# A change to a kernel

A Trainium2 kernel in Tile. Each change is traced through the code before it is run; then its result is given, and at the end why.

## The inputs

From the reference program:

~~~python
D_MODEL = 1024
BATCH = 1
SEQ = 512
DEPTH = 2
HEAD_DIM = 64
A_Q_HEADS = 8
A_KV_HEADS = 2
A_BLOCK = 128
WINDOW = 128
ROPE_THETA = 10000.0
B_HEADS = 8
GRID_W = 64
NA_MAX_KH = 8
NA_KW = 16
NA_QBLOCK_W = 16
NA_SPAN_W = 2 * NA_KW
A_Q_DIM = A_Q_HEADS * HEAD_DIM
A_KV_DIM = A_KV_HEADS * HEAD_DIM
B_DIM = B_HEADS * HEAD_DIM
ATTN_IN = A_Q_DIM + 2 * A_KV_DIM + 3 * B_DIM
ATTN_OUT = A_Q_DIM + B_DIM
SSM_D_INNER = 2 * D_MODEL
SSM_HEAD_DIM = 64
SSM_HEADS = SSM_D_INNER // SSM_HEAD_DIM
SSM_GROUPS = 8
SSM_STATE = 128
SSM_CONV = 5
SSM_CHUNK = 128
SSM_CONV_DIM = SSM_D_INNER + 2 * SSM_GROUPS * SSM_STATE
SSM_IN = SSM_D_INNER + SSM_CONV_DIM + 2 * SSM_HEADS
D_FF = 4 * D_MODEL
DN_ALPHA = (2 * DEPTH) ** 0.25
DN_BETA = (8 * DEPTH) ** -0.25
LN_EPS = 1e-5
RMS_EPS = 1e-5
NEG_INF = -1e30
N_ATTN_LAYERS = (DEPTH + 1) // 2
N_SSM_LAYERS = DEPTH // 2
kernel_name = "hybrid_window_natten_ssd_encoder"
_drawn_inputs = setup_inputs
def setup_inputs(seed: int = 0) -> dict:
    key = jax.random.key(seed)
    ks = jax.random.split(key, 20)
    f32 = jnp.float32
    nrm = lambda k, shp, sc: jax.random.normal(k, shp, f32) * sc
    dt0 = jnp.exp(jax.random.uniform(ks[9], (N_SSM_LAYERS, 2 * SSM_HEADS), f32,
                                     jnp.log(1e-3), jnp.log(1e-1)))
    return {
        "x": nrm(ks[0], (BATCH, SEQ, D_MODEL), 1.0),
        "attn_w_in": nrm(ks[1], (N_ATTN_LAYERS, D_MODEL, ATTN_IN), D_MODEL ** -0.5),
        "attn_sink": nrm(ks[2], (N_ATTN_LAYERS, A_Q_HEADS), 1.0),
        "attn_rpb": nrm(ks[3], (N_ATTN_LAYERS, B_HEADS, 2 * NA_MAX_KH - 1, 2 * NA_KW - 1), 0.1),
        "attn_w_out": nrm(ks[4], (N_ATTN_LAYERS, ATTN_OUT, D_MODEL), ATTN_OUT ** -0.5 * DN_BETA),
        "ssm_w_in": nrm(ks[5], (N_SSM_LAYERS, D_MODEL, SSM_IN), D_MODEL ** -0.5),
        "ssm_conv_w": nrm(ks[6], (N_SSM_LAYERS, SSM_CONV, SSM_CONV_DIM), SSM_CONV ** -0.5),
        "ssm_conv_b": nrm(ks[7], (N_SSM_LAYERS, SSM_CONV_DIM), 0.02),
        "ssm_dt_bias": dt0 + jnp.log(-jnp.expm1(-dt0)),
        "ssm_A_log": jnp.log(jax.random.uniform(ks[10], (N_SSM_LAYERS, 2, SSM_HEADS), f32, 1.0, 16.0)),
        "ssm_D": 1.0 + nrm(ks[11], (N_SSM_LAYERS, SSM_HEADS), 0.05),
        "ssm_norm_w": 1.0 + nrm(ks[12], (N_SSM_LAYERS, SSM_D_INNER), 0.05),
        "ssm_w_out": nrm(ks[13], (N_SSM_LAYERS, SSM_D_INNER, D_MODEL), SSM_D_INNER ** -0.5 * DN_BETA),
        "mlp_w1": nrm(ks[14], (DEPTH, D_MODEL, D_FF), D_MODEL ** -0.5),
        "mlp_w2": nrm(ks[15], (DEPTH, D_FF, D_MODEL), D_FF ** -0.5 * DN_BETA),
        "ln1_g": 1.0 + nrm(ks[16], (DEPTH, D_MODEL), 0.05),
        "ln1_b": nrm(ks[17], (DEPTH, D_MODEL), 0.02),
        "ln2_g": 1.0 + nrm(ks[18], (DEPTH, D_MODEL), 0.05),
        "ln2_b": nrm(ks[19], (DEPTH, D_MODEL), 0.02),
    }
def setup_inputs(seed=0):
    import zlib
    import numpy as np
    out = dict(_drawn_inputs(seed))
    spreads = {}
    factors = {'attn_sink': 8.0,
     'attn_rpb': 8.0,
     'ssm_conv_b': 5.224,
     'ssm_D': 6.158,
     'ssm_norm_w': 3.328}
    for name, (base, spread) in spreads.items():
        noise = np.random.default_rng([zlib.crc32(name.encode()), seed]).standard_normal(out[name].shape)
        drawn = base * np.exp(spread * noise) if base else spread * noise
        out[name] = __import__('jax').numpy.asarray(drawn.astype(out[name].dtype))
    for name, factor in factors.items():
        out[name] = (out[name] * factor).astype(out[name].dtype)
    return out
~~~

## The kernel

This version passes the check below. Parts that the changes do not touch are left out, as marked.

~~~python
from contextlib import ExitStack
import numpy as np
import concourse.bass as bass
import concourse.tile as tile
from concourse import mybir
from concourse._compat import with_exitstack
F32 = mybir.dt.float32
F32R = mybir.dt.float32r
AF = mybir.ActivationFunctionType
ALU = mybir.AluOpType
PSUM = bass.MemoryType.PSUM
DRAM = bass.MemoryType.DRAM
P = 128
T = 512
D = 1024
NT = T // P
KD = D // P
NEG = -1.0e30
ALPHA = 4.0 ** 0.25
LN_EPS = 1e-5
RMS_EPS = 1e-5
QSCALE = 0.125
# ... lines 23 to 29 stand in the diff
_INS = [
    "x", "xT", "w_att", "w_vb", "w_ao", "w_dt", "w_ssm", "w_so", "w_m1", "w_m2",
    "rpb", "sink", "ln", "conv_w", "conv_b", "dt_bias", "a_log", "d_skip", "norm_w",
    "c_ident", "c_cos", "c_sin", "c_amask", "c_nmask", "c_trif", "c_trib", "c_dmask",
]
class Weights:
    def __init__(self, nc, pool, sources, ahead, in_order):
# ... lines 37 to 44 left out
        self.at = 0
    def prepare(self, after=(), between=None):
        if self.at >= len(self.sources):
            return
        nc = self.nc
        src = self.sources[self.at]
        wide = self.wide_from <= self.at < self.wide_until and (self.at - self.wide_from) % (4 + self.extra) < self.extra
        pool = self.pools[1 if wide else 0]
        self.at += 1
        n = src.shape[1]
        raw = pool.tile([P, 1024], F32, name="w_raw")
        if self.lent:
            hi, lo = self.lent.pop(0)
        else:
            hi = pool.tile([P, 1024], F32R, name="w_hi")
            lo = pool.tile([P, 1024], F32R, name="w_lo")
        eng = nc.gpsimd if self.at - 1 in ON_POOL else nc.vector
        for cols in (slice(0, n),) if between is None else (slice(0, n // 2), slice(n // 2, n)):
            nc.sync.dma_start(out=raw[:, cols], in_=src[:, cols])
            split = [nc.scalar.activation(hi[:, cols], raw[:, cols], AF.Copy),
                     eng.tensor_tensor(lo[:, cols], raw[:, cols], hi[:, cols].bitcast(F32), op=ALU.subtract)]
            for ins in split:
                for first in after:
                    if first.ins.engine == ins.ins.engine:
                        self.in_order(ins, first)
            if between is not None:
                between()
        self.ready.append((hi, lo))
    def widen(self, pool, extra, n):
        self.extra = extra
        self.pools = [self.pools[0], pool]
        self.wide_from = self.at + 4 - len(self.ready)
        self.wide_until = self.at - len(self.ready) + n
    def pop(self):
        return self.ready.pop(0) if self.ready else self.next()
    def next(self, after=()):
        while len(self.ready) < self.ahead + 1 and self.at < len(self.sources):
            self.prepare(after)
        return self.ready.pop(0)
class Slots:
    def __init__(self, pool):
        self.pool = pool
    def hi(self, dtype=F32R):
        return self.pool.tile([P, KD, T], dtype, name="hi")
    def lo(self, dtype=F32R):
        return self.pool.tile([P, KD, T], dtype, name="lo")
# ... lines 91 to 93 left out
def tile_encoder_trunk(ctx: ExitStack, tc: tile.TileContext, a: dict, out: bass.AP, stop=None):
    nc = tc.nc
    PE, ACT, DVE, POOL = nc.tensor, nc.scalar, nc.vector, nc.gpsimd
    const = ctx.enter_context(tc.tile_pool(name="const", bufs=1))
    slots_a = Slots(ctx.enter_context(tc.tile_pool(name="slots_a", bufs=1)))
    slots_b = Slots(ctx.enter_context(tc.tile_pool(name="slots_b", bufs=1)))
    w_pool = ctx.enter_context(tc.tile_pool(name="w", bufs=4))
# ... lines 101 to 129 left out
    weights = Weights(nc, w_pool, sources, 3, in_order)
# ... lines 131 to 136 left out
    with tc.tile_pool(name="xload", bufs=KD) as xload:
# ... lines 138 to 142 left out
        ks = iter(range(KD))
        weights.prepare(between=lambda: load_x(next(ks)))
# ... lines 145 to 174 left out
    def split3(ps, lhs_h, lhs_l, rhs_h, rhs_l, first, last):
        PE.matmul(ps, lhs_h, rhs_h, start=first, stop=False)
        PE.matmul(ps, lhs_h, rhs_l, start=False, stop=False)
        PE.matmul(ps, lhs_l, rhs_h, start=False, stop=last)
    def project(ps, chunk, xh, xl, cols=slice(0, T), m=P):
        wh = chunk[0][:, :KD * m].rearrange("p (k m) -> p k m", k=KD)
        wl = chunk[1][:, :KD * m].rearrange("p (k m) -> p k m", k=KD)
        for k in range(KD):
            split3(ps[:m, cols], wh[:, k, :], wl[:, k, :], xh[k][:, cols], xl[k][:, cols],
                   k == 0, k == KD - 1)
    def project_steps(ps, chunk, xh, xl):
        for k in range(KD):
            split3(ps, chunk[0][:, k * P:k * P + P], chunk[1][:, k * P:k * P + P], xh[k], xl[k],
                   k == 0, k == KD - 1)
            yield
    def run(steps):
        for _ in steps:
            pass
    def split_out(src, hi, lo):
        ACT.activation(hi, src, AF.Copy)
        return DVE.tensor_tensor(lo, src, hi.bitcast(F32), op=ALU.subtract)
    def sweep_lead(yh, yl, banks, chunks, n, first=0):
        for c in range(first, first + chunks):
            wh, wl = weights.next()
            for kk in range(2):
                k = 2 * c + kk
                while len(yh) <= k:
                    yield
                for t in range(NT):
                    ts = slice(t * P, t * P + P)
                    split3(banks[t], yh[k][:, ts], yl[k][:, ts],
                           wh[:, kk * 512:kk * 512 + 512], wl[:, kk * 512:kk * 512 + 512],
                           k == 0, k == n - 1)
                    yield
    class Main:
        def __init__(self, stack, li, load_from, x_slots, h_slots):
            self.x_slots, self.h_slots = x_slots, h_slots
            self.res_pool = stack.enter_context(tc.tile_pool(name=f"res{li}", bufs=1))
            self.tmp = stack.enter_context(tc.tile_pool(name=f"lntmp{li}", bufs=2))
            self.lnp = stack.enter_context(tc.tile_pool(name=f"lnp{li}", bufs=1))
            self.bank = banks_of(stack, {"b": 2, "t": 2})
            self.res = [self.res_pool.tile([P, D], F32, name=f"res{t}") for t in range(NT)]
            for t in range(NT):
                nc.sync.dma_start(out=self.res[t], in_=load_from[t * P:(t + 1) * P, :])
        def more_weights(self, bufs, n):
            self.w2_ctx = tc.tile_pool(name="w2", bufs=bufs)
            weights.widen(self.w2_ctx.__enter__(), bufs, n)
        def fewer_weights(self):
            self.w2_ctx.__exit__(None, None, None)
        def load_ln(self, row):
            self.g = self.lnp.tile([P, D], F32, name="ln_g")
# ... lines 226 to 232 stand in the diff
                    between()
                cols = slice(hf * 512, hf * 512 + 512)
                lead = n if hf == 0 else n - 8
                if hf == 0 and begun is not None:
                    banks = begun
                else:
                    banks = [mm_bank() if hf == 0 else self.bank("t" if n > 8 and t < 2 else "b") for t in range(NT)]
                    for _ in sweep_lead(yh, yl, banks, lead // 2, n):
                        pass
                tail = [weights.pop() if c else weights.next() for c in range((n - lead) // 2)]
# ... lines 243 to 252 stand in the diff
                    if tail:
                        ts = slice(t * P, t * P + P)
                        for c, (wh, wl) in enumerate(tail):
                            for kk in range(2):
                                k = lead + 2 * c + kk
                                wc = slice(kk * 512, kk * 512 + 512)
                                split3(banks[t], yh[k][:, ts], yl[k][:, ts], wh[:, wc], wl[:, wc],
                                       k == 0, k == n - 1)
                    self.drain(r, banks[t], scale_res)
                    if finish is not None:
                        if t == 0:
                            self.stats = self.lnp.tile([P, NT, 6], F32, name="stats")
                        DVE.bn_stats(self.stats[:, t, :], r)
                    if tail:
                        weights.prepare()
        def drain(self, r, ps, scale_res):
            if scale_res:
# ... lines 270 to 277 stand in the diff
                pieces = 2 if t == NT - 1 and lead == 0 else 1
                w = 512 // pieces
                stats = self.tmp.tile([P, 1 + pieces, 6], F32, name=f"stats{pieces}")
                for p in range(pieces):
# ... lines 282 to 289 stand in the diff
                            wc = slice(kk * 512 + p * w, kk * 512 + p * w + w)
                            split3(ps, yh[k][:, ts], yl[k][:, ts], wh[:, wc], wl[:, wc],
# ... lines 292 to 304 stand in the diff
            neg = self.tmp.tile([P, 1], F32, name="neg")
            ve = self.tmp.tile([P, 1], F32, name="ve")
            DVE.tensor_scalar(ve, mv[:, 1:2], LN_EPS, None, op0=ALU.add)
            DVE.tensor_scalar(neg, mv[:, 0:1], -1.0, None, op0=ALU.mult)
            rstd = self.tmp.tile([P, 1], F32, name="rstd")
            POOL.tensor_tensor(rstd, ve, half, op=ALU.pow)
            halves = [slice(hf * 512, hf * 512 + 512) for hf in range(2)]
            us = [self.tmp.tile([P, 512], F32, name="ln_u") for _ in halves]
            for u, cols in zip(us, halves):
                DVE.scalar_tensor_tensor(u, self.res[t][:, cols], neg, self.g[:, cols],
# ... lines 315 to 322 stand in the diff
        def transpose(self, t):
            ts = slice(t * P, t * P + P)
            for kk in range(KD // 4):
                ks = slice(kk * 4, kk * 4 + 4)
                ps = self.bank("t")
                for j in range(4):
# ... lines 329 to 338 stand in the diff
                for i in range(n):
# ... lines 340 to 345 stand in the diff
        def mlp(self, layer, ends):
            xh, xl = rows_of(self.xT[0]), rows_of(self.xT[1])
            hh, hl = rows_of(self.h_slots.hi()), rows_of(self.h_slots.lo())
            def act(ps, i):
                r = self.tmp.tile([P, T], F32, name="relu")
                s = self.tmp.tile([P, T], F32, name="sq")
                ACT.activation(r, ps, AF.Relu)
                ACT.activation(hh[i], r, AF.Square)
                DVE.tensor_tensor(s, r, r, op=ALU.mult)
                DVE.tensor_tensor(hl[i], s, hh[i].bitcast(F32), op=ALU.subtract)
            for q in range(4):
# ... lines 357 to 361 left out
                for i in range(first, 8):
                    ps = mm_bank()
                    project(ps, weights.next(), xh, xl)
                    act(ps, i)
                if q == 3:
                    self.load_ln(2 * layer + 1)
                self.sweep(hh, hl, q == 0, **(ends if q == 3 else {}))
        def overlapped(self, then=None):
            def finish(t):
                if t == 0:
# ... lines 372 to 378 stand in the diff
        bank = banks_of(stack, {"o": 1, "s": 2, "t": 1})
        cos = ap.tile([P, T], F32)
        sin = ap.tile([P, T], F32)
        amask = ap.tile([P, 384], F32)
        nmask = ap.tile([P, 3, 32], F32)
# ... lines 384 to 390 left out
        DVE.tensor_scalar(nsink, sink, -1.0, None, op0=ALU.mult)
        def rope(ps):
            sw = wk.tile([P, T], F32, name="sw", bufs=1)
            for q, s in enumerate((1, 0, 3, 2)):
                ACT.activation(sw[32 * q:32 * q + 32, :], ps[32 * s:32 * s + 32, :], AF.Copy)
            r = wk.tile([P, T], F32, name="rot", bufs=1)
            DVE.tensor_tensor(r, ps, cos, op=ALU.mult)
            POOL.tensor_tensor(sw, sw, sin, op=ALU.mult)
            DVE.tensor_tensor(r, r, sw, op=ALU.add)
            return r
        def stack_q(src):
            res = []
            for e in range(2):
# ... lines 404 to 406 left out
                ACT.activation(st[s, :], src[s, :], AF.Copy, scale=QSCALE)
                DVE.scalar_tensor_tensor(st[o, :], src[s, :], QSCALE, st[s, :].bitcast(F32),
                                         op0=ALU.mult, op1=ALU.subtract)
                res.append(st)
            return res
        def stack_k(src, e, kh, kl):
            s = slice(64 * e, 64 * e + 64)
            o = slice(64 - 64 * e, 128 - 64 * e)
            ACT.activation(kh[s, :], src[s, :], AF.Copy)
            ACT.activation(kh[o, :], src[s, :], AF.Copy)
            DVE.tensor_tensor(kl[s, :], src[s, :], kh[s, :].bitcast(F32), op=ALU.subtract)
            DVE.tensor_tensor(kl[o, :], src[s, :], kh[s, :].bitcast(F32), op=ALU.subtract)
            return kh, kl
        def proj(ps):
            return project_steps(ps, weights.next(), xh, xl)
        vb_d = dram.tile([T, 512], F32, name="vb_d")
        banks = [mm_bank() for _ in range(NT)]
        for c in range(4):
            wh, wl = weights.next()
            for kk in range(2):
                k = 2 * c + kk
                for t in range(NT):
                    ts = slice(t * P, t * P + P)
                    split3(banks[t], xh[k][:, ts], xl[k][:, ts],
# ... lines 431 to 489 left out
        class UnitA:
# ... lines 491 to 494 left out
            def scores(self):
# ... lines 496 to 510 left out
                hs = slice(2 * self.pair, 2 * self.pair + 2)
# ... lines 512 to 549 left out
        class UnitB:
            def __init__(self, pair, j, env):
                self.pair, self.j, self.env = pair, j, env
            def scores(self):
# ... lines 554 to 566 left out
                for e in range(2):
                    es = slice(256 * e, 256 * e + 256)
                    DVE.tensor_tensor_reduce(
                        s[:, es], s_ps[:, es], env["bias"][e][NA_TYPE[j]].rearrange("p r c -> p (r c)"),
                        1.0, NEG, ALU.add, ALU.max, rm[:, e:e + 1])
                DVE.tensor_scalar(nm, rm, -1.0, None, op0=ALU.mult)
# ... lines 573 to 577 left out
                POOL.tensor_tensor(s_v, s_v, bc(rc.unsqueeze(2), [P, 2, 256]), op=ALU.mult)
                self.s = s
            def turn(self):
# ... lines 581 to 584 left out
                ACT.activation(self.pt, t_ps, AF.Copy)
                yield
                yield
# ... lines 588 to 602 left out
        envs = [{} for _ in range(8)]
        preparations = [prepare_a(i // 2, envs[i]) if i % 2 == 0 else prepare_b(i // 2, envs[i])
                        for i in range(8)]
        yh, yl = [], []
        oh, ol = [], []
        begun = {}
        def first_sweep():
            begun["banks"] = [mm_bank() for _ in range(NT)]
# ... lines 611 to 627 stand in the diff
            p = i // 4
            if i % 4 == 0 and p < 8:
                if p + 2 < 8:
                    if filler is not None:
                        run(filler)
                    filler = preparations[p + 2]
                elif p == 6:
                    run(filler)
                    filler = first_sweep()
            def fill(slot):
                for _ in range(int(rates[p][4 * (i % 4) + slot])):
                    next(filler, None)
# ... lines 640 to 642 left out
            if 0 <= i - lag < len(units):
                for slot, _ in enumerate(units[i - lag].turn()):
# ... lines 645 to 648 left out
            if 0 <= i - lag - 1 < len(units):
                o_ps = units[i - lag - 1].values()
                if o_ps is not None:
                    if not yh:
                        oh, ol = rows_of(slots_b.hi()), rows_of(slots_b.lo())
                    h1, h2 = oh[len(yh)], ol[len(yh)]
                    split_out(o_ps, h1, h2)
                    yh.append(h1)
                    yl.append(h2)
            fill(3)
        run(filler)
        return yh, yl, begun["banks"]
    def flat(t):
        return t.rearrange("p c h -> p (c h)")
    def step_sizes(main, ps):
        u_h = main.tmp.tile([P, T], F32, name="relu")
        ACT.activation(u_h[:64, :], ps[:64, :], AF.Identity, bias=dtb)
        dps = main.bank("t")
# ... lines 667 to 670 left out
        DVE.scalar_tensor_tensor(e, u, -1.0, u, op0=ALU.mult, op1=ALU.max)
        pin(ACT.activation(e, e, AF.Exp, scale=-1.0))
        DVE.tensor_scalar(w, e, 1.0, None, op0=ALU.add)
        d = main.tmp.tile([P, T], F32, name="sq")[:, :256]
        DVE.scalar_tensor_tensor(d, w, -1.0, e, op0=ALU.add, op1=ALU.subtract)
        DVE.reciprocal(e, w)
        DVE.tensor_tensor(d, d, e, op=ALU.mult)
        pin(ACT.activation(w, w, AF.Ln))
        DVE.tensor_tensor(w, w, d, op=ALU.subtract)
        DVE.scalar_tensor_tensor(w, u, 0.0, w, op0=ALU.max, op1=ALU.add)
        DVE.tensor_scalar(flat(ac_tok), w, 1.0e-37, None, op0=ALU.max)
        pin(ACT.activation(flat(ac_tok), flat(ac_tok), AF.Ln))
        DVE.tensor_tensor(wdec, dt_tok, bc(an.unsqueeze(1), [P, NT, 64]), op=ALU.mult)
# ... lines 684 to 688 left out
    def ssd(stack, main, banks, finish):
        xh, xl = rows_of(main.xT[0]), rows_of(main.xT[1])
        late = stack.enter_context(tc.tile_pool(name="ssdl", bufs=2))
# ... lines 692 to 724 left out
        def conv(ps, i, name, bufs):
            acc = wk.tile([P, T], F32, name=name, bufs=bufs)
            ACT.activation(acc, ps, AF.Identity, bias=cb_[:, i:i + 1], scale=cw[:, i, 2:3])
            for k, lo_o, lo_i, n in ((0, 2, 0, T - 2), (1, 1, 0, T - 1), (3, 0, 1, T - 1), (4, 0, 2, T - 2)):
                DVE.scalar_tensor_tensor(acc[:, lo_o:lo_o + n], ps[:, lo_i:lo_i + n], cw[:, i, k:k + 1],
                                         acc[:, lo_o:lo_o + n], op0=ALU.mult, op1=ALU.add)
            return acc
        full = [P, NT, P]
        y_tiles = []
        tiles = {}
        at = [0]
        tasks = []
        def due():
            while tasks and tasks[0][0] <= at[0]:
                tasks.pop(0)[2]()
        def later(step, fn):
            tasks.append((step, len(tasks) and max(t[1] for t in tasks) + 1, fn))
            tasks.sort(key=lambda t: t[:2])
        def fill_to(n):
            while at[0] < n:
                due()
                next(steps, None)
                at[0] += 1
# ... lines 748 to 750 left out
        def convolved(i, name, bufs, key):
            ps = mm_bank()
            yield from project_steps(ps, weights.next(), xh, xl)
            tiles[key] = conv(ps, i, name, bufs)
        def spare():
            def pairs(name, bufs, n):
                return [wk.tile([P, T], F32R, name=name, bufs=bufs) for _ in range(n)]
            yield pairs("bt", 2, 1) + pairs("ct", 2, 1)
            yield pairs("xs", 4, 2)
            for _ in range(2):
                t = wk.tile([P, 2, T], F32R, name="r", bufs=2)
                yield t[:, 0, :], t[:, 1, :]
            for _ in range(1):
                t = wk.tile([P, 2, T], F32R, name="tb", bufs=2)
                yield t[:, 0, :], t[:, 1, :]
            yield pairs("e", 6, 2)
            yield pairs("z", 2, 2)
            yield [late.tile([P, T], F32R, name="m", bufs=3) for _ in range(2)]
        def gate(g, j, ps):
            z = wk.tile([P, T], F32, name="z", bufs=2)
# ... lines 771 to 778 stand in the diff
                zs = [banks[3]] if g == 0 else []
                for j in range(len(zs), 2):
                    zs.append(mm_bank())
                    yield from project_steps(zs[j], weights.next(), xh, xl)
                for j in range(2):
                    later(base + (0 if g == 0 else 33 if g < G - 1 else 2 + 6 * j), lambda g=g, j=j, ps=zs[j]: gate(g, j, ps))
                if g == 0:
                    for j in range(2):
                        yield from convolved(j, "xs", 4, ("x", 0, j))
                        later(at[0] + 6, lambda j=j: silu(("x", 0, j)))
                    yield from convolved(17, "bt", 2, ("b", 1))
                    yield from convolved(25, "ct", 2, ("c", 1))
                if g + 1 < G:
                    for n in "bc":
                        later(base + (41 if g == 0 else 34), lambda n=n, g=g: silu((n, g + 1)))
# ... lines 794 to 800 stand in the diff
            hf = 4 * g + h
            v = {}
            def loads():
                v["r"] = wk.tile([P, 2, T], F32, name="r", bufs=2)
                for d in range(2):
                    nc.sync.dma_start(out=v["r"][:, d, :],
                                      in_=ac_d[32 * d + hf:32 * d + hf + 1, :].partition_broadcast(P))
            def masks():
                v["x"] = wk.tile([P, 2, NT, P], F32, name="tb", bufs=2)
                POOL.tensor_tensor(v["x"], v["r"].rearrange("p d (c l) -> p d c l", c=NT),
                                   bc(dmask.unsqueeze(2), [P, 2, NT, P]), op=ALU.add)
            def exps(d, c):
                pin(ACT.activation(v["x"][:, d, c, :], v["x"][:, d, c, :], AF.Exp,
                                   bias=ac_tok[:, c, 32 * d + hf:32 * d + hf + 1]))
            def sums():
                es[g, h] = wk.tile([P, NT, P], F32, name="e", bufs=6)
                POOL.tensor_tensor(es[g, h], v["x"][:, 0], v["x"][:, 1], op=ALU.add)
            later(load, loads)
            later(mask, masks)
            for i in range(8):
                later(exp + i // 2, lambda i=i: exps(i // NT, i % NT))
            later(total, sums)
        def decay_rows(g, j, load, exp):
            r2 = []
            def loads():
                r2.append(late.tile([P, 2, 384], F32, name="r2", bufs=3))
                for d in range(2):
                    for q in range(2):
                        row = 32 * d + 4 * g + 2 * j + q
                        c0 = P - P * d
                        nc.sync.dma_start(out=r2[0][64 * q:64 * q + 64, d, :],
                                          in_=ac_d[row:row + 1, c0:c0 + 384].partition_broadcast(64))
            def exps():
                pin(ACT.activation(r2[0], r2[0], AF.Exp))
                rs[g, j] = r2[0]
            later(load, loads)
            later(exp, exps)
        def to_tok(src, name, dve=False):
# ... lines 839 to 844 left out
            else:
                ACT.activation(t.rearrange("p c f -> p (c f)"), ps, AF.Copy)
            return t
        def scaled(g, ys):
# ... lines 849 to 853 left out
            DVE.tensor_tensor(qs[0], qs[0], qs[1], op=ALU.add)
            yield
            sps = bank("aux")
            if g + 1 < G:
# ... lines 858 to 861 left out
                ACT.activation(sums, sps[:, :P], AF.Copy)
                yield
# ... lines 864 to 870 left out
            rstd = late.tile([P, NT], F32, name="rstd", bufs=2)
            DVE.tensor_scalar(rstd, sums, 1.0 / 256.0, RMS_EPS, op0=ALU.mult, op1=ALU.add)
            POOL.tensor_tensor(rstd, rstd, bc(half, [P, NT]), op=ALU.pow)
            row = late.tile([P, T], F32, name="q1", bufs=1)
            yield
            if g + 1 < G:
                tps = bank("aux")
                PE.transpose(tps[:NT, :P], rstd, ident)
                rt = late.tile([P, T], F32, name="q0", bufs=1)[:NT, :P]
                ACT.activation(rt, tps[:NT, :P], AF.Copy)
                nc.sync.dma_start(out=rs_d[g].rearrange("(c l) -> c l", c=NT), in_=rt)
                nc.sync.dma_start(out=row, in_=rs_d[g:g + 1, :].partition_broadcast(P))
                yield
            else:
                wide = late.tile([P, NT, P], F32, name="q0", bufs=1)
                ACT.activation(wide, bc(rstd.unsqueeze(2), full), AF.Copy)
# ... lines 887 to 889 left out
            for j, y in enumerate(ys):
                DVE.scalar_tensor_tensor(y, y, nw[:, 2 * g + j:2 * g + j + 1], row, op0=ALU.mult, op1=ALU.mult)
            y_tiles.extend(ys)
        y_big = slots_b.hi(F32), slots_b.lo(F32)
        steps = stream()
        for i, (col, name) in enumerate(((16, "bt"), (24, "ct"))):
            tiles[name[0], 0] = conv(banks[1 + i], col, name, 2)
        for name in "bc":
            later(3, lambda name=name: silu((name, 0)))
        fill_to(12)
        dt_sums()
        later(30, dt_exps)
        for g in range(G):
            o = 16 + 48 * g
# ... lines 904 to 915 stand in the diff
            n = 4 if g in (1, G - 1) else 0
            for h in range(2):
                p = o + 5 * h + n
                decay_inner(g, 2 + h, o - 7 + 4 * h, p, p + 6, p + 11)
                if g + 1 < G:
                    decay_inner(g + 1, h, p + 7, p + 12, p + 17, p + 22)
            if g + 1 < G:
                decay_rows(g + 1, 0, o + 20, o + 31)
        ys = None
# ... lines 925 to 932 stand in the diff
                m = late.tile([P, NT, P], F32, name="m", bufs=3)
                DVE.tensor_tensor(m, cb, es.pop((g, h)), op=ALU.mult)
                ms.append(m)
            def weighted(j, d):
                t = late.tile([P, 3, 2, 64], F32, name=f"xw{j}{d}", bufs=1)
                hd = 32 * d + 4 * g + 2 * j
                DVE.tensor_tensor(t, x_tok[j][:, d:d + 3, :].rearrange("p c (h e) -> p c h e", h=2),
                                  bc(wdec[:, d:d + 3, hd:hd + 2].unsqueeze(3), [P, 3, 2, 64]), op=ALU.mult)
                xw[j, d] = t
            def from_states(j, d):
# ... lines 943 to 950 left out
                DVE.tensor_tensor(r[:, d, :], ops_[:, :384], r[:, d, :], op=ALU.mult)
            def within(j):
                yps = bank("y")
                for c in range(NT):
                    cs = slice(c * P, c * P + P)
                    for e in range(2):
                        PE.matmul(yps[64 * e:64 * e + 64, cs], x_tok[j][:, c, 64 * e:64 * e + 64],
                                  ms[2 * j + e][:, c, :], start=True, stop=True)
                y = y_big[g // 4][:, 2 * (g % 4) + j, :]
                DVE.scalar_tensor_tensor(y, xs[j], dsk[:, 2 * g + j:2 * g + j + 1], yps,
                                         op0=ALU.mult, op1=ALU.add)
                r = rs.pop((g, j))
                POOL.tensor_tensor(y[:, P:], y[:, P:], r[:, 0, :], op=ALU.add)
                POOL.tensor_tensor(y[:, :384], y[:, :384], r[:, 1, :], op=ALU.add)
                def gated(g=g):
                    DVE.tensor_tensor(y, y, tiles.pop(("z", g, j)), op=ALU.mult)
                later(at[0] + 5, gated)
                return y
            if g > 0:
                norm = scaled(g - 1, ys)
                later(o + 7, lambda norm=norm: next(norm))
            wait()
            bt, ct = tiles.pop(("b", g)), tiles.pop(("c", g))
# ... lines 974 to 979 left out
            wait()
# ... lines 981 to 983 left out
            xw = {}
            ms = []
            for j in range(2):
                wait()
                xs.append(tiles.pop(("x", g, j)))
# ... lines 989 to 998 stand in the diff
                ps = bank("aux")
                for d in range(2):
                    c = s if d == 0 else 3 - s
                    for j in range(2):
                        PE.matmul(ps[:, d * 256 + j * P:d * 256 + j * P + P], b_tok[:, c, :],
# ... lines 1004 to 1007 left out
                if s == 0:
                    ACT.activation(pf, ps, AF.Copy)
                else:
                    POOL.tensor_tensor(pv, prev[-1],
                                       bc(cdec[:, s - 1, :, 4 * g:4 * g + 4].unsqueeze(3), [P, 2, 4, 64]),
                                       op=ALU.mult)
                    DVE.tensor_tensor(pf, pf, ps, op=ALU.add)
# ... lines 1015 to 1024 stand in the diff
            from_states(0, 1)
# ... lines 1026 to 1031 stand in the diff
            from_states(1, 1)
            wait()
            ys.append(within(1))
        norm = scaled(G - 1, ys)
        fill_to(at[0] + 7)
        next(norm)
        fill_to(at[0] + 6)
        next(norm)
        fill_to(at[0] + 5)
        run(norm)
        fill_to(at[0] + 80)
        run(steps)
        return y_tiles
    def out_rows(t):
        return out[t * P:(t + 1) * P, :]
    def store_halves(main, t):
        for hf in range(2):
            cols = slice(hf * 512, hf * 512 + 512)
            nc.sync.dma_start(out=out_rows(t)[:, cols], in_=main.res[t][:, cols])
    def body():
        with ExitStack() as st:
            yh, yl, begun = attention(st)
        x2_d = dram.tile([T, D], F32, name="x2_d")
        with ExitStack() as st:
            main = Main(st, 0, a["x"], slots_a, slots_b)
            main.more_weights(4, 68)
            main.load_ln(0)
            if stop == "attn":
                main.sweep(yh, yl, True, lambda t: nc.sync.dma_start(out=out_rows(t), in_=main.res[t]), begun)
                main.fewer_weights()
                return
            main.sweep(yh, yl, True, begun=begun, **main.overlapped())
            if stop == "mlp0":
                main.mlp(0, {"finish": lambda t: nc.sync.dma_start(out=out_rows(t), in_=main.res[t])})
                main.fewer_weights()
                return
            main.mlp(0, main.overlapped(
                lambda t: nc.sync.dma_start(out=x2_d[t * P:(t + 1) * P, :], in_=main.res[t])))
            banks = main.first_tiles(4, (64, P, P, P),
                                     lambda i, ps: step_sizes(main, ps[0]) if i == 1 else None)
            main.fewer_weights()
        yh, yl = [], []
        begun = []
        def split_y(y, pool_hi, pool_lo):
            split_out(y, pool_hi, pool_lo)
# ... lines 1077 to 1089 stand in the diff
                ys = ssd(st, main, banks, first_sweep)
        with ExitStack() as st:
            main = Main(st, 1, x2_d, slots_b, slots_a)
            main.load_ln(2)
            main.more_weights(1, 9)
            yp = tc.tile_pool(name="yh", bufs=1)
            ypool = yp.__enter__()
# ... lines 1097 to 1104 stand in the diff
                main.sweep(yh, yl, True, lambda t: nc.sync.dma_start(out=out_rows(t), in_=main.res[t]), begun)
                yp.__exit__(None, None, None)
                main.fewer_weights()
                return
            def lend():
                free = [t.rearrange("p (c k) n -> p c (k n)", k=2) for t in (slots_a.hi(), slots_a.lo())]
                return [(free[0][:, i, :], free[1][:, i, :]) for i in range(4)]
            main.sweep(yh, yl, True, begun=begun, between=split_again, lend=lend, **main.overlapped())
            yp.__exit__(None, None, None)
            main.fewer_weights()
            main.more_weights(4, 64)
            main.mlp(1, {"finish": lambda t: store_halves(main, t)})
            main.fewer_weights()
# ... lines 1118 to 1151 left out
def _layout(v):
# ... lines 1153 to 1157 left out
    cols = [wi[:, 512:640], wi[:, 640:768], wi[:, 0:512]]
# ... lines 1159 to 1168 left out
    cols = [wb[0], wc[0], wz[0], wx[0], wb[1], wc[1], wx[1]]
# ... lines 1170 to 1211 left out
~~~

## The check

Each version is built for the chip and then run in the instruction-level simulator with its race detector on. The run must end, and the outputs must be finite and agree with the reference within bounds. A version can fail by a data race, a semaphore race, a deadlock, NaN or inf, wrong values, a read of memory that it has not written, or a refusal by the build. The simulator fills memory that was never written with NaN and refuses most reads of bytes that still belong to an earlier tile. Tile gives a tile its slot at its first write; tiles of one tag take their slots in the order in which the code first writes them, while other ready work may be reordered; a deadlock over slots is found when the kernel is built.

## Change 1, to the kernel above

~~~diff
--- before.py
+++ after.py
@@ -23,7 +23,7 @@
 ON_POOL = (50, 79, 82, 86, 87, 88, 90, 91, 92, 95, 119, 121, 127, 129, 138, 139, 140, 141, 143, 147, 150, 151, 153, 154, 160, 161, 163, 167, 168, 171, 179)
 G = 8
 E = mybir.EngineType
-SO_ORDER = tuple(range(1, 9)) + (0,) + tuple(range(9, 16))
+SO_ORDER = tuple(range(2, 10)) + (0, 1) + tuple(range(10, 16))
 NA_START = (0, 8, 24, 32)
 NA_TYPE = (0, 1, 1, 2)
 NA_OFF = (16, 8, 0)
@@ -226,7 +226,7 @@
             self.b = self.lnp.tile([P, D], F32, name="ln_b")
             nc.sync.dma_start(out=self.g, in_=a["ln"][2 * row:2 * row + 1, :].partition_broadcast(P))
             nc.sync.dma_start(out=self.b, in_=a["ln"][2 * row + 1:2 * row + 2, :].partition_broadcast(P))
-        def sweep(self, yh, yl, scale_res, finish=None, begun=None, within=None, between=None, lend=None):
+        def sweep(self, yh, yl, scale_res, finish=None, begun=None, ends=False, between=None, lend=None):
             n = len(yh)
             for hf in range(2):
                 if hf == 1 and between is not None:
@@ -243,10 +243,8 @@
                 if hf == 1 and finish is not None:
                     if lend is not None:
                         weights.lent = lend()
-                    for _ in range(4):
-                        weights.prepare()
                     with tc.manual_schedule(engines={E.PE, E.Activation, E.DVE, E.Pool}):
-                        self.last_half(yh, yl, banks, tail, lead, n, scale_res, finish, within)
+                        self.last_half(yh, yl, banks, tail, lead, n, scale_res, finish, ends)
                     continue
                 for t in range(NT):
                     r = self.res[t][:, cols]
@@ -270,8 +268,7 @@
                 self.drained = DVE.scalar_tensor_tensor(r, r, ALPHA, ps, op0=ALU.mult, op1=ALU.add)
             else:
                 DVE.tensor_tensor(r, r, ps, op=ALU.add)
-        def last_half(self, yh, yl, banks, tail, lead, n, scale_res, finish, within):
-            left = iter(())
+        def last_half(self, yh, yl, banks, tail, lead, n, scale_res, finish, ends):
             for t in range(NT):
                 ts = slice(t * P, t * P + P)
                 r = self.res[t][:, 512:]
@@ -282,8 +279,11 @@
                     pc = slice(p * w, p * w + w)
                     ps = (self.bank("b") if p else banks[t])[:, pc]
                     for c, (wh, wl) in enumerate(tail):
-                        if t == NT - 1 and within is not None and c == (0, 2)[pieces == 1] and p == pieces - 1:
-                            within()
+                        if ends and t == 2 and c == 2:
+                            self.transpose(0)
+                        if ends and t == 3 and c == (0, 2)[pieces == 1] and p == pieces - 1:
+                            self.transpose(1)
+                            weights.prepare()
                             run(left)
                         for kk in range(2):
                             k = lead + 2 * c + kk
@@ -292,13 +292,15 @@
                                    k == 0, k == n - 1)
                     self.drain(r[:, pc], ps, scale_res)
                     DVE.bn_stats(stats[:, 1 + p, :], r[:, pc])
-                if t == 2 and within is not None:
-                    self.transpose(0)
+                if t == 3:
+                    weights.prepare()
                 DVE.tensor_copy(stats[:, 0, :], self.stats[:, t, :])
                 left = self.norm(t, stats, finish)
                 next(left)
-                if t != 2 or within is None:
+                if t != 2 or not ends:
                     run(left)
+                if t in (0, 3):
+                    weights.prepare()
         def norm(self, t, stats, finish):
             mv = self.tmp.tile([P, 2], F32, name="mv")
             DVE.bn_aggr(mv, stats)
@@ -315,8 +317,8 @@
                                          op0=ALU.add, op1=ALU.mult)
             yield
             for u, cols in zip(us, halves):
-                self.last = DVE.scalar_tensor_tensor(self.res[t][:, cols], u, rstd, self.b[:, cols],
-                                                     op0=ALU.mult, op1=ALU.add),
+                DVE.scalar_tensor_tensor(self.res[t][:, cols], u, rstd, self.b[:, cols],
+                                         op0=ALU.mult, op1=ALU.add)
             finish(t)
         def new_xT(self):
             self.xT = self.x_slots.hi(), self.x_slots.lo()
@@ -329,10 +331,12 @@
                     k = kk * 4 + j
                     PE.transpose(ps[:, j * P:j * P + P], self.res[t][:, k * P:k * P + P], ident)
                 ps_v = ps.rearrange("p (j t) -> p j t", j=4)
-                split_out(ps_v, self.xT[0][:, ks, ts], self.xT[1][:, ks, ts])
+                hi, lo = self.xT[0][:, ks, ts], self.xT[1][:, ks, ts]
+                self.turned = (ACT.activation(hi, ps_v, AF.Copy),
+                               DVE.tensor_tensor(lo, ps_v, hi.bitcast(F32), op=ALU.subtract))
         def first_tiles(self, n, m=P, then=None):
             xh, xl = rows_of(self.xT[0]), rows_of(self.xT[1])
-            chunks = [weights.next(self.last) for i in range(n)]
+            chunks = [weights.pop() for i in range(n)]
             banks = [mm_bank() for _ in range(n)]
             ms = m if isinstance(m, tuple) else (m,) * n
             for hf in range(2):
@@ -340,6 +344,9 @@
                     project(banks[i], chunks[i], xh, xl, slice(hf * 256, hf * 256 + 256), ms[i])
                     if hf == 0 and i in (1, 2):
                         self.transpose(i + 1)
+                    if hf == 0 and i == 2:
+                        for _ in range(3):
+                            weights.prepare(self.turned)
                     if hf == 1 and then is not None:
                         then(i, banks)
             return banks
@@ -372,7 +379,7 @@
                     self.new_xT()
                 if then is not None:
                     then(t)
-            return {"finish": finish, "within": lambda: self.transpose(1)}
+            return {"finish": finish, "ends": True}
     def attention(stack):
         ap = stack.enter_context(tc.tile_pool(name="att", bufs=1))
         wk = stack.enter_context(tc.tile_pool(name="attw", bufs=2))
@@ -611,17 +618,17 @@
             begun["gen"] = sweep_lead(yh, yl, begun["banks"], 4, 8)
             yield from begun["gen"]
         run(preparations[0])
+        run(preparations[1])
         v_ps = bank("s")
         for c in range(NT):
             PE.transpose(v_ps[:, c * P:c * P + P], vaT[:, c * P:c * P + P], ident)
         ACT.activation(va.rearrange("p c d -> p (c d)"), v_ps, AF.Copy)
-        run(preparations[1])
         units = []
         for i in range(8):
             units += [(UnitA if i % 2 == 0 else UnitB)(i // 2, n, envs[i]) for n in range(4)]
         filler = None
         lag = 2
-        rates = ("0000221020000001", "2002002200202121", "0000112000002011", "1010100024110140",
+        rates = ("2000201010000002", "2002002200202121", "0000112000002011", "1010100024110140",
                  "1010001010010201", "0100411101003103", "2000100014101201", "1202111000000310",
                  "032230112224")
         for i in range(len(units) + lag + 1):
@@ -771,8 +778,11 @@
             pin(ACT.activation(z, ps, AF.Silu))
             tiles["z", g, j] = z
         def stream():
+            sweep = finish(y_tiles, spare())
             for g in range(G):
                 base = 16 + 48 * g
+                if g == G - 1:
+                    later(base, lambda: next(sweep))
                 if 0 < g < G - 1:
                     yield from convolved(16 + g + 1, "bt", 2, ("b", g + 1))
                     yield from convolved(24 + g + 1, "ct", 2, ("c", g + 1))
@@ -794,7 +804,7 @@
                     for j in range(2):
                         yield from convolved(2 * (g + 1) + j, "xs", 4, ("x", g + 1, j))
                         later(base + (38, 46)[j], lambda j=j, g=g: silu(("x", g + 1, j)))
-            yield from finish(y_tiles, spare())
+            yield from sweep
         es = {}
         rs = {}
         def decay_inner(g, h, load, mask, exp, total):
@@ -904,12 +914,12 @@
             if g == 0:
                 for h, at_steps in enumerate(((14, 20, 31, 36), (15, 23, 35, 40), (25, 37, 40, 45), (26, 41, 45, 50))):
                     decay_inner(0, h, *at_steps)
-                decay_rows(0, 0, 30, 47)
-                decay_rows(0, 1, 31, 48)
+                decay_rows(0, 0, 30, 40)
+                decay_rows(0, 1, 31, 44)
                 decay_inner(1, 0, 38, 46, 50, 56)
                 decay_inner(1, 1, 42, 51, 64, 69)
                 decay_rows(1, 0, 55, 69)
-                decay_rows(1, 1, 60, 69)
+                decay_rows(1, 1, 62, 70)
                 continue
             if g > 1:
                 decay_rows(g, 1, o - 6, o + (20 if g == G - 1 else 1))
@@ -925,8 +935,9 @@
         for g in range(G):
             o = 16 + 48 * g
             times = iter([o + n for n in (
-                (0, 5, 8, 16, 28, 29, 30, 32, 35, 36, 39, 41, 42, 44, 46, 48) if g == 0 else
-                (0, 0, 3, 5, 12, 16, 18, 19, 22, 27, 30, 31, 35, 39, 40, 45))])
+                (0, 5, 8, 17, 29, 30, 31, 32, 32, 36, 37, 39, 40, 41, 42, 45) if g == 0 else
+                (0, 0, 3, 5, 15, 16, 19, 21, 25, 27, 28, 31, 32, 34, 35, 38) if g == G - 1 else
+                (0, 0, 4 if g == 1 else 3, 6 if g == 1 else 5, 18, 19, 22, 28, 30, 30, 31, 35, 38, 39, 40, 45))])
             def wait():
                 fill_to(next(times))
             def inner(h):
@@ -989,10 +1000,6 @@
                 x_tok.append(to_tok(xs[j], f"xtok{j}"))
                 for d in range(2):
                     later(max(at[0] + 1, 31), lambda j=j, d=d: weighted(j, d))
-            for _ in range(2):
-                wait()
-                if g > 0:
-                    next(norm)
             prev = []
             for s in range(3):
                 wait()
@@ -1015,10 +1022,10 @@
                 prev.append(pv)
             for h in range(3):
                 later(at[0] + 1 + h, lambda h=h: inner(h))
-            wait()
-            if g > 0:
-                next(norm)
-                later(at[0] + 10, lambda norm=norm: run(norm))
+            for _ in range(2):
+                wait()
+                if g > 0:
+                    next(norm)
             wait()
             from_states(0, 0)
             wait()
@@ -1026,6 +1033,10 @@
             wait()
             ys = [within(0)]
             later(at[0] + 1, lambda: inner(3))
+            wait()
+            if g > 0:
+                next(norm)
+                later(at[0] + 8, lambda norm=norm: run(norm))
             wait()
             from_states(1, 0)
             wait()
@@ -1077,13 +1088,15 @@
             yh.append(pool_hi)
             yl.append(pool_lo)
         def first_sweep(y_tiles, spare):
+            for i in range(2):
+                split_y(y_tiles[i], *next(spare))
+            yield
             hs, ls = rows_of(slots_a.hi()), rows_of(slots_a.lo())
-            split_y(y_tiles[0], *next(spare))
             begun.extend([mm_bank() for _ in range(NT)])
             for n, _ in enumerate(sweep_lead(yh, yl, begun, 8, 16)):
                 if n % 3 == 0 and len(yh) < min(16, len(y_tiles)):
                     i = len(yh)
-                    split_y(y_tiles[i], *((hs[i - 1], ls[i - 1]) if i < 9 else next(spare)))
+                    split_y(y_tiles[i], *((hs[i - 2], ls[i - 2]) if i < 10 else next(spare)))
                 yield
         with ExitStack() as st:
             with tc.manual_schedule(engines={E.PE, E.Activation, E.DVE, E.Pool}):
@@ -1097,8 +1110,8 @@
             hs = rows_of(ypool.tile([P, KD, T], F32R, name="y_hi"))
             ls = rows_of(ypool.tile([P, KD, T], F32R, name="y_lo"))
             def split_again():
-                yh[:] = yh[1:9] + hs
-                yl[:] = yl[1:9] + ls
+                yh[:] = yh[2:10] + hs
+                yl[:] = yl[2:10] + ls
                 for i, k in enumerate(SO_ORDER[8:]):
                     in_order(split_out(ys[k], hs[i], ls[i]), main.drained)
             if stop == "ssm":
~~~

### Trace

1. Hunks in order.
- `SO_ORDER` becomes 2..9, 0, 1, 10..15.
- `sweep` takes `ends` in place of `within`, and the four `weights.prepare()` calls ahead of the manual schedule are gone.
- `last_half` gains `prepare()` calls at the end of t=0, inside t=3, after t=3's drains and at its end. `transpose(0)` moves to t=2, c=2, and `transpose(1)` is called directly.
- `norm` drops `self.last`. `transpose` keeps `self.turned`.
- `first_tiles` pops its chunks and prepares three more after i=2. `overlapped` returns `ends`.
- Attention: order of `run(preparations[1])`, and one row of `rates`.
- `stream` makes the sweep generator early and takes its first step at base 352.
- `ssd`: new times for `decay_rows` and the waits; the norm steps move.
- `first_sweep` splits y 0 and y 1 first, then yields. `split_again` uses `[2:10]`.

2. `SO_ORDER` and `split_again`. y 0 goes to bt/ct and y 1 to xs. For i=2..9 the target is `hs[i - 2]`, rows 0..7, so `yh[2:10]` holds y 2..9, which equals `SO_ORDER[:8]`. The remaining eight, 0, 1, 10..15, are split anew from `ys[k]`. The spares needed are 2 + 6 = 8; the generator yields bt/ct, xs, r, r, tb, e, z, m, which is 8. The lines that use `SO_ORDER` for the weight rows are left out. The printed indices agree.

3. Can the step at 352 take live tiles? `stream` at g=0 takes 8+16+16+16 = 56 steps and g=1..6 take 48 each, so g=7 starts at 344 and its z projections end at 359. The task at 352 therefore runs before `yield from sweep` is reached at 360. The xs spares replace x(6,0) and x(6,1), last read by `within` of g=6, the later at 304+45 = 349, emitted earlier. b 6 and c 6 are older still. This closes on emission order.

4. Waits per group: 2, then 2 for x, 3 for states, 2 for norm, 1 each for from_states(0,0), (0,1), within(0), norm, (1,0), (1,1), within(1): 16. Each new tuple has 16 entries. For g=0, exps of r2 run at 40 and 44, while from_states(0,0) is at 16+36 = 52 and from_states(1,0) at 57. The load of r2(1,1) at 62 follows within(0) at 55, which frees the first of three slots. inner(0..2) run at 48, 49, 50, with e sums at 36, 40, 45. In g=7 inner runs at 372..374 and the sum of (7,2) is at 367; inner(3) at 384 follows the sum at 372. `run(norm)` falls at 392, before scaled(7) starts at 397. All are ordered.

5. Weight slots. `w_pool` has `bufs=4`. `more_weights(4, 68)` sets `self.wide_from = self.at + 4 - len(self.ready)`. Let c0 be the next chunk to be consumed: wide_from = c0+4 and wide_until = c0+68. A chunk is wide when `(self.at - self.wide_from) % (4 + self.extra) < self.extra`, modulus 8. The first sweep's half 0 was begun in attention, so its tail is c0..c0+3, in w. The next four, c0+4..c0+7, are in w2, a fresh pool. There the prepare at the end of t=0 needs nothing from the tail, so the first call closes.

6. The mlp of layer 0. Each q uses 8 chunks for h, then 4 for half 0 (`lead = n`), then 4 for half 1: 16, times 4 is 64. For q=3 that gives h c0+52..59, half 0 c0+60..63 and tail c0+64..67. For the tail, at − wide_from is 60..63 and modulo 8 is 4..7, so the tail is in w and fills all four slots of `w_hi` and `w_lo`. The next chunk is c0+68, and `self.at < self.wide_until` is false for it, so it goes to w as well. `lent` is empty in Main 0. Its `w_hi` slot is therefore that of tail[0], c0+64.

7. When is tail[0] released? In `last_half`, every t runs `for c, (wh, wl) in enumerate(tail)`. At t=3 with n=8, lead is 0, so `pieces` is 2; the last read of tail[0] is t=3, p=1, c=0.

8. Where does c0+68's write stand? `if t in (0, 3): weights.prepare()` is called inside `tc.manual_schedule(engines={E.PE, E.Activation, E.DVE, E.Pool})`, so its `nc.scalar.activation(hi[:, cols], raw[:, cols], AF.Copy)` is fixed on ScalarE after t=0 and before all later ScalarE work of the block. Earlier, the four calls stood before the block, not fixed inside it, and could be placed later. The Trainium skill's PSUM page states that the ScalarE queue is strict FIFO, so nothing behind that activation passes it.

9. Can PE reach t=3, p=1, c=0 without ScalarE? At t=2, c=2, `transpose(0)` takes two "t" banks, one per kk, of `{"b": 2, "t": 2}`; its evacuation `ACT.activation(hi, ps_v, AF.Copy)` is emitted after the prepare. At t=3, c=0, p=1, `transpose(1)` comes before the matmul and needs a "t" bank, both still held by transpose(0). For n=8 the sweep's own banks are "b", so no other "t" slot exists. PE waits for ScalarE's evacuation; that stands behind the activation of c0+68; that waits for PE's matmul on tail[0], which stands behind `transpose(1)`. The circle is closed.

10. Does the engine of `lo` matter? If it is DVE, DVE stops before t=1's drain. If it is GpSimd, the `pow` of t=1 stops and so does DVE's last half of the norm. Neither opens the circle; step 9 holds with ScalarE alone. `ends` is true here, since `main.mlp(0, main.overlapped(...))` passes it at q=3.

11. Remaining places. Main 1's first sweep takes lent tiles for its four prepares, and its later call has no `ends` and three prepares left. `first_tiles` would pop four ready chunks. The three `prepare(self.turned)` calls come after all tail reads. `self.last` has no reader left in the printed lines. The attention changes only reorder work and filler counts.

12. Weighing: the ssd retiming closes on its counts. The prepare at the end of t=0 in the last mlp sweep of layer 0 needs a slot still held by tail[0], in a fixed order, on every schedule. The forecast is a slot deadlock found when the kernel is built; doubt remains only over left-out mlp lines.

Verdict before the run: it deadlocks (chance of passing: 9 in 100).

### Result

The version deadlocked.

~~~text
DeadlockException: Deadlock detected!
Tile w_hi_4936 (needed by I-4939, InstActivation from kernel.py::64) is waiting for a slot of tag 'w_hi' (without tag= or offset=, a tile's tag is its name) of pool 'w' (bufs=4); all of that tag's slots are held by w_hi_4780, w_hi_4810, w_hi_4840, w_hi_4883.
Tile w_raw_5248 (needed by I-5251, InstDMACopy from kernel.py::63) is waiting for a slot of tag 'w_raw' (without tag= or offset=, a tile's tag is its name) of pool 'w' (bufs=4); all of that tag's slots are held by w_raw_4935, w_raw_5080, w_raw_5115, w_raw_5137.
If the tiles on a line above must be live at the same time, raise bufs= for their tag or give some of them another tag.
  line 1221, in kernel: with tile.TileContext(nc, schedule_with_timeline_sim=True) as tc:
~~~

## Trying a fix

Steps 6 to 9 found it: w_hi_4936 is chunk c0+68, and the four holders from w_hi_4780 to w_hi_4883 are the tail. The w_raw line for w_raw_5248 is the backlog behind it. The early prepare needs another pool: `w2`, whose four slots half 0 has freed.

~~~diff
--- before.py
+++ after.py
@@ -1066,5 +1066,5 @@
         with ExitStack() as st:
             main = Main(st, 0, a["x"], slots_a, slots_b)
-            main.more_weights(4, 68)
+            main.more_weights(4, 72)
             main.load_ln(0)
             if stop == "attn":
~~~

Offsets 64 to 67 from `wide_from` are 0 to 3 modulo 8, so c0+68 to c0+71 reuse the `w2` slots of c0+60 to c0+63. `first_tiles` consumes them before `fewer_weights`, and the three later chunks go to `w` after the tail. No pool grows. The risk is a fault in the retimed ssd or in the reordered first sweep that the deadlock hid, though their counts and slot orders close on the printed lines. Chance of passing: 84 in 100.

The patched version passed the check.

The pass confirms that the patch cures the fault: the order set by `tc.manual_schedule` stays, and the early chunks take slots already read out. It gives up no part of the change, and the printed lines show no second place to mend. The retimed ssd hunks passed only together with the rest, so none is proven alone. The patched version was not run on a chip.

## Why change 1 failed

The rule comes from the code: a fixed order must not put a slot's new writer before work that the release of the slot waits for, directly or through other engines. Before the change, the four `weights.prepare()` calls stood ahead of the `tc.manual_schedule` block. Their activations could be placed after the tail's last reads, so the end of the wide range at 68 did no harm.

On a chip. The build stops while the instructions are being ordered, so no program exists and nothing reaches a chip.

The trace in hindsight. Steps 6 to 9 decided it, and the message confirms the tag, the pool and the four holders.

Step 5 holds: half 0 of the first sweep takes its four chunks in `sweep_lead` inside attention, before `more_weights` fixes c0, so that sweep's tail is c0 to c0+3 and the prepare at the end of t=0 goes to `w2`.

The result settles step 12's doubt over left-out mlp lines. The message does not name the PE and ScalarE legs of step 9. They rest on the printed order, and the pass of the patched version agrees with them without testing them apart.

To carry over. When a prefetch moves into a manually ordered block, count which pool and slot its chunk takes at the last sweep, where the wide range ends, and check that the slot's last reader does not wait, directly or through other engines, for work that stands behind that prefetch in the fixed order.
